# A change to a kernel

A Trainium2 kernel in raw Bass. Each change is traced through the code before it is run; then its result is given, and at the end why.

## The inputs

From the reference program:

~~~python
D_MODEL = 1024
BATCH = 1
SEQ = 512
DEPTH = 2
N_MEM = 256
D_HYENA = 256
RW_HEADS = 6
RW_HEAD_DIM = 64
D_RWKV = RW_HEADS * RW_HEAD_DIM
GDN_HEADS = 6
GDN_HEAD_DIM = 64
D_GDN = GDN_HEADS * GDN_HEAD_DIM
D_MIX = D_HYENA + D_RWKV + D_GDN
HY_SHORT = 3
HY_BANDS = 16
HY_EMB = 1 + 2 * HY_BANDS
HY_FFN = 64
HY_FAST_DECAY = 0.3
HY_SLOW_DECAY = 1.5
HY_TARGET = 1e-2
RW_LORA_W = 64
RW_LORA_A = 64
RW_LORA_G = 128
RW_DECAY_SCALE = 0.606531
RW_GN_EPS = 64e-5
GDN_SHORT = 3
GDN_CHUNK = 64
XA_HEADS = 4
XA_HEAD_DIM = D_MODEL // XA_HEADS
D_FF = 2816
NORM_EPS = 1e-6
HY_COLS = 3 * D_HYENA
RW_COLS = 3 * D_RWKV + 2 * RW_LORA_W + 2 * RW_LORA_A + RW_LORA_G
GDN_COLS = 4 * D_GDN + 4 * GDN_HEADS
IN_COLS = HY_COLS + RW_COLS + GDN_COLS
kernel_name = "hybrid_hyena_rwkv7_gdn_encoder"
~~~

The reference program's inputs, by name, type and shape:

~~~text
x: float32 [1, 512, 1024]
mem: float32 [1, 256, 1024]
norm_ffn1: float32 [2, 1024]
ffn1_w1: float32 [2, 1024, 2816]
ffn1_w3: float32 [2, 1024, 2816]
ffn1_w2: float32 [2, 2816, 1024]
norm_mix: float32 [2, 1024]
w_in: float32 [2, 1024, 3864]
w_out: float32 [2, 1024, 1024]
hy_conv_w: float32 [2, 3, 768]
hy_conv_b: float32 [2, 768]
hy_freq: float32 [2, 64]
hy_w1: float32 [2, 33, 64]
hy_b1: float32 [2, 64]
hy_w2: float32 [2, 64, 64]
hy_b2: float32 [2, 64]
hy_w3: float32 [2, 64, 512]
hy_decay: float32 [2, 512]
hy_bias: float32 [2, 256]
rw_mu_prev: float32 [2, 1536]
rw_mu_next: float32 [2, 1536]
rw_w_lora: float32 [2, 2, 64, 384]
rw_w0: float32 [2, 2, 384]
rw_a_lora: float32 [2, 2, 64, 384]
rw_a0: float32 [2, 2, 384]
rw_g_lora: float32 [2, 128, 384]
rw_k_k: float32 [2, 384]
rw_k_a: float32 [2, 384]
rw_r_k: float32 [2, 384]
rw_gn_w: float32 [2, 384]
rw_gn_b: float32 [2, 384]
gdn_conv_w: float32 [2, 3, 1152]
gdn_a_log: float32 [2, 2, 6]
gdn_dt_bias: float32 [2, 2, 6]
gdn_norm_w: float32 [2, 64]
norm_xattn: float32 [2, 1024]
xa_wq: float32 [2, 1024, 1024]
xa_wk: float32 [2, 1024, 1024]
xa_wv: float32 [2, 1024, 1024]
xa_wo: float32 [2, 1024, 1024]
mem_norm: float32 [1024]
norm_ffn2: float32 [2, 1024]
ffn2_w1: float32 [2, 1024, 2816]
ffn2_w3: float32 [2, 1024, 2816]
ffn2_w2: float32 [2, 2816, 1024]
norm_final: float32 [1024]
~~~

## The kernel

This version passes the check below. Parts that the changes do not touch are left out, as marked.

~~~python
from contextlib import ExitStack
import numpy as np
import concourse.bass as bass
from concourse import mybir
F32 = mybir.dt.float32
F32R = mybir.dt.float32r
ALU = mybir.AluOpType
ACT = mybir.ActivationFunctionType
P = 128
D_MODEL, SEQ, DEPTH, N_MEM, D_FF = 1024, 512, 2, 256, 2816
KT = D_MODEL // P
TT = SEQ // P
FB = D_FF // P
HY_C = 2
PAIRS = 3
# ... lines 16 to 20 left out
XA_HEADS, XA_DIM = 4, 256
# ... lines 22 to 27 left out
U_FFN_UP = 0
U_FFN_DOWN = FB
N_FFN = FB + FB // 2
U_LORA = N_FFN
U_FILTER = U_LORA + 2
U_HYENA = U_FILTER + 1
U_DFT = U_HYENA + 2 * HY_C
U_RWKV = U_DFT + 4
U_GDN = U_RWKV + 2 * PAIRS
U_WOUT = U_GDN + 2 * PAIRS
U_XQ = U_WOUT + KT // 2
U_XK = U_XQ + KT // 2
U_XV = U_XK + KT // 2
U_XO = U_XV + KT // 2
U_FFN2 = U_XO + KT // 2
U_PAD = U_FFN2 + N_FFN
UNITS = U_PAD + U_PAD % 2
S_FFN1 = 0
S_WOUT = S_FFN1 + N_FFN
S_XQ = S_WOUT + KT // 2
S_XO = S_XQ + KT // 2
S_FFN2 = S_XO + KT // 2
SPLIT_UNITS = S_FFN2 + N_FFN
assert SPLIT_UNITS % 2 == 0
A_FFN1, A_WOUT, A_XQ, A_XO, A_FFN2 = range(5)
# ... lines 53 to 69 left out
C_MEM, C_FINAL = 0, KT
_n = 0
K_ID = _cols(P)
K_ONES = _cols(P)
# ... lines 74 to 81 left out
def shape_constants():
# ... lines 83 to 89 left out
    for d in range(2):
# ... lines 91 to 93 left out
        at = K_RWTRI + d * 2 * P
# ... lines 95 to 99 left out
        for m in range(LEVELS):
            b = 2 ** m
            target, source = (row, col) if d == 0 else (col, row)
            ok = (target // (2 * b) == source // (2 * b)) & (target // b % 2 == 1) & (source // b % 2 == 0)
# ... lines 104 to 127 left out
        self.sem, self.per = sem, per
    def at(self, it, k):
        return it * self.per + k
def trunk_program(nc, xT, memT, units, cols, gcols, consts, out, dump=None, layers=DEPTH):
    ctx = ExitStack()
    with ctx:
# ... lines 134 to 141 left out
        def sig(name, per=1):
            return Signal(ctx.enter_context(nc.semaphore(name)), per)
        x = sb("x", [P, KT, SEQ])
        h = sb("h", [P, KT, SEQ])
        memn = sb("memn", [P, KT, N_MEM])
# ... lines 147 to 150 left out
        gc = sb("gcols_sb", [P, 2 * KT])
        cl = sb("cl", [P, N_COLS])
        clj = sb("clj", [P, RWC])
        eps = sb("eps", [P, 2])
# ... lines 155 to 162 left out
        bank = [psum[:, i, :] for i in range(8)]
        ident = kon[:, K_ID:K_ID + P]
        ones = kon[:, K_ONES:K_ONES + P]
# ... lines 166 to 175 left out
        at = [0]
# ... lines 177 to 186 left out
        sq = carve(KT, SEQ)
        std = carve(SEQ)
        rstd = carve(SEQ)
        at[0] = 0
# ... lines 191 to 200 left out
        at[0] = 0
        gx, ge, gl = (carve(TT, 2 * HEADS) for _ in range(3))
        gtok = carve(TT, 2 * HEADS)
        at[0] = 0
# ... lines 205 to 210 left out
        at[0] = 0
# ... lines 212 to 215 left out
        at[0] = 4 * SEQ + TT * 512 * 2 + 512 + 256 + 2 * TT * 256
# ... lines 217 to 221 left out
        at[0] = 0
# ... lines 223 to 238 left out
        at[0] = late
# ... lines 240 to 246 left out
        at[0] = 0
# ... lines 248 to 264 left out
        at[0] = late + 8 * TT * 2 * P
        gs1, gs2, gr1, gr2 = (carve(SEQ) for _ in range(4))
        at[0] = 0
        qT = carve(KT, SEQ)
        kmT = carve(KT, N_MEM)
        vm = carve(2, D_MODEL)
        prob = carve(TT, N_MEM)
# ... lines 272 to 274 left out
        at[0] = FB * SEQ + 4 * UNIT
# ... lines 276 to 280 left out
        x_in = sig("inputs_loaded")
        lay_cols = sig("layer_columns_ready")
        J = {n: sig("joined_" + n, 4 * k) for n, k in
             dict(start=1, ffn=1, norm=1, lora=1, filter=1, hyena=1, dft=1, rwkv=1, gdn=1, proj=1, attn=1,
                  layer=1).items()}
        n_sq, n_sum, n_std = (sig(n, k) for n, k in
                                      (("squares_ready", KT), ("square_sum_ready", 1), ("std_ready", 1)))
# ... lines 288 to 293 stand in the diff
        ga_t, ga_g = sig("gate_rows_ready", 1), sig("gate_sums_ready", 1)
        fl_ps, fl_arg, fl_h = sig("filter_layer_ready", 2), sig("filter_argument_ready", 2), sig("filter_sine_ready", 2)
        fl_out, fl_e, fl_k, fl_abs, fl_sum, fl_s = (sig(n, k) for n, k in (
            ("filter_taps_ready", TT), ("filter_window_ready", TT), ("filter_windowed", TT), ("filter_abs_ready", TT),
            ("filter_sum_ready", 1), ("filter_sum_copied", 1)))
        hy_ps, hy_base, hy_cv = sig("hyena_projected", 3 * 2), sig("hyena_base_ready", 3 * 2), sig("hyena_u_ready", 2)
        hy_tp = sig("hyena_u_turned", 2)
# ... lines 301 to 327 left out
        pj_done = sig("projection_added", 4)
# ... lines 329 to 335 left out
        def tap(eng, where, what):
            if dump is not None:
# ... lines 338 to 340 left out
        def settle(eng):
            eng.sem_inc(passed.sem, 1)
        def join(eng, name, it, k, idle=False):
            s = J[name]
            if idle:
                eng.sem_inc(s.sem, 1)
            else:
                eng.drain().then_inc(s.sem, 1)
            eng.wait_ge(s.sem, s.at(it, 4 * k))
            settle(eng)
# ... lines 351 to 354 left out
        def _(sp):
            sp.dma_start(kon[:, :], consts).then_inc(consts_in.sem, 16)
            sp.dma_start(cols_all[:, :, :], cols).then_inc(consts_in.sem, 16)
            sp.dma_start(gc[:, :], gcols).then_inc(consts_in.sem, 16)
            sp.dma_start(sc[:, 8192:8192 + KT * N_MEM].rearrange("p (a b) -> p a b", a=KT), memT).then_inc(x_in.sem, 16)
            sp.dma_start(x[:, :, :], xT).then_inc(x_in.sem, 16)
            with sp.Fori(0, layers * UNITS // 2, 1) as n2:
                n = n2 * 2
# ... lines 363 to 369 stand in the diff
        def _(pe):
# ... lines 371 to 382 stand in the diff
                for k in range(KT):
                    last = mm(dst, w[:, k, :], src[:, k, 0:width], start=k == 0, stop=k == KT - 1)
                last.then_inc(done.sem, 1)
            def products(dst, w_h, w_l, a_h, a_l, start=False, stop=False):
                mm(dst, w_h, a_h, start=start, stop=False)
                mm(dst, w_h, a_l, start=False, stop=False)
                return mm(dst, w_l, a_h, start=False, stop=stop)
            def two_blocks(b, dsts, a_h, a_l, source=None):
                wh, wl = (w[b].rearrange("p (m k c) -> p m k c", m=2, k=KT) for w in (w_hi, w_lo))
                for k in range(KT):
                    if source is not None:
                        pe.wait_ge(as_lo.sem, as_lo.at(source, k + 1))
# ... lines 395 to 398 left out
            def ffn(l, which, n0, source):
                with pe.Fori(0, FB // 2, 1) as j:
                    it = (l * 2 + which) * (FB // 2) + j
                    for s in range(2):
                        pe.wait_ge(ws_lo.sem, ws_lo.at(l, n0 + s + 1) + j * 2)
                        pe.wait_ge(f_u.sem, it * 2 + (s + 1))
                        two_blocks((n0 + s) % 2, [bank[2 * s + m][:, :] for m in range(2)], a_hi, a_lo,
                                   None if s else l * SPLIT_SOURCES + source).then_inc(ws_done.sem, 1)
                n0 += FB
# ... lines 408 to 414 left out
                pe.wait_ge(ws_lo.sem, ws_lo.at(l, n0 + 1))
                down(n0, range(4, 8), (0,), first=True)
                pe.wait_ge(f_u.sem, ((l * 2 + which) + 1) * FB + 2)
                down(n0, range(4), (0,), first=True)
                down(n0, range(8), (1,)).then_inc(ws_done.sem, 1)
                with pe.Fori(0, 4, 1) as j:
                    for s in range(2):
                        pe.wait_ge(ws_lo.sem, ws_lo.at(l, n0 + s + 2) + j * 2)
                        down(n0 + 1 + s, range(8), (0, 1)).then_inc(ws_done.sem, 1)
                pe.wait_ge(ws_lo.sem, ws_lo.at(l, n0 + 10))
                down(n0 + 9, range(8), (0, 1)).then_inc(ws_done.sem, 1)
                pe.wait_ge(ws_lo.sem, ws_lo.at(l, n0 + 11))
                wh, wl = (w[n0 % 2].rearrange("p (k c) -> p k c", k=2) for w in (w_hi, w_lo))
                for m in range(KT):
                    for k in range(2):
# ... lines 430 to 435 stand in the diff
                for m, (unit, half) in enumerate(((U_LORA, 0), (U_LORA, 1), (U_LORA + 1, 0))):
                    project(bank[m][:, :], unit % 2, half, h, l, unit, lo_ps)
                w = ring[(U_LORA + 1) % 2][:, KT * P:KT * P + KT * 24].rearrange("p (k c) -> p k c", k=KT)
                for t in range(TT):
                    for k in range(KT):
                        last = mm(bank[3][:, t * 24:t * 24 + 24], h[:, k, t * P:(t + 1) * P], w[:, k, :],
                                  start=k == 0, stop=k == KT - 1)
# ... lines 443 to 455 left out
            def hyena_filter(l):
                w = ring[U_FILTER % 2]
                pe.wait_ge(full[(U_FILTER) % 2].sem, landed(l, U_FILTER))
                settle(pe)
# ... lines 460 to 462 left out
                settle(pe)
# ... lines 464 to 469 left out
                for t in range(TT):
                    pe.wait_ge(fl_abs.sem, fl_abs.at(l, t + 1))
                    last = mm(bank[6][:, :], ones, filt_e[:, t, :], start=t == 0, stop=t == TT - 1)
# ... lines 473 to 475 left out
            def hyena(l):
                for c in range(HY_C):
                    for m in range(3):
                        unit = U_HYENA + 2 * c + m // 2
                        project(bank[4 * c + m][:, :], unit % 2, m % 2, h, l, unit, hy_ps)
# ... lines 481 to 487 left out
                for part, flt in ((0, kplus), (1, kminus)):
                    unit = U_DFT + part
                    pe.wait_ge(full[(unit) % 2].sem, landed(l, unit))
                    w = ring[unit % 2][:, :].rearrange("p (t f) -> p t f", t=TT)
                    for f in range(TT):
                        for half, src in ((0, utok), (1, flt)):
                            for t in range(TT):
                                last = mm(bank[4 * part + f][:, half * 256:half * 256 + 256], w[:, t, f * P:(f + 1) * P],
                                          src[:, t, :], start=t == 0, stop=t == TT - 1)
# ... lines 497 to 501 left out
                for c in range(HY_C):
                    for part, src in ((0, prA), (1, prB)):
                        w = ring[(U_DFT + part) % 2][:, :].rearrange("p (f t) -> p f t", f=TT)
                        for f in range(TT):
                            last = mm(bank[c][:, :], src[:, f, c * P:(c + 1) * P], w[:, f, :],
# ... lines 507 to 535 left out
            def scan(turn, A, R, V, LK, MB, MK, Bt, Kt_, Zs, Ts, Us):
                s = scan_sig
                pe.wait_ge(s["z0"].sem, s["z0"].at(turn, 1))
                for c in range(TT):
                    for d in range(2):
# ... lines 541 to 543 left out
                        for hh in range(2):
                            r = slice(hh * HD, hh * HD + HD)
                            g = 2 * d + hh
                            last = mm(bank[2 * d + hh][:, 0:HD], A[d](t)[r, :], Zs[d][r, :], start=True, stop=LK is None)
                            if LK is not None:
# ... lines 549 to 560 left out
                    for d in range(2):
                        t = c if d == 0 else TT - 1 - c
                        pe.wait_ge(s["u"][d].sem, s["u"][d].at(turn, c + 1))
                        if c < TT - 1:
                            for hh in range(2):
                                r = slice(hh * HD, hh * HD + HD)
                                last = mm(bank[6 + d][r, P:P + HD], Bt[d](t)[:, r], Us[d][:, r], start=True, stop=Kt_ is None)
                                if Kt_ is not None:
                                    last = mm(bank[6 + d][r, P:P + HD], Kt_[d][:, t, r], V[:, t, r], start=False, stop=True)
                            last.then_inc(s["zps"][d].sem, 1)
                        for hh in range(2):
# ... lines 572 to 574 left out
                            mm(o, Us[d][:, r], MB[g](t), start=False, stop=MK is None)
                            if MK is not None:
                                mm(o, V[:, t, r], MK[g](t), start=False, stop=True)
            def rwkv(l, j):
# ... lines 579 to 614 left out
                for n, (src, b) in enumerate(((BTt[0], 4), (KTt[0], 5), (vT, 1), (BTt[1], 6), (KTt[1], 7))):
# ... lines 616 to 619 left out
                    for t in range(TT):
                        last = pe.transpose(bank[b][:, t * P:(t + 1) * P], src[:, t * P:(t + 1) * P], ident)
                    last.then_inc(rw_tp.sem, 1)
                for d in range(2):
                    for n in range(4):
                        src = (BTt, KTt)[n // 2][d]
# ... lines 626 to 629 left out
                        for e in range(2):
                            t = 2 * (n % 2) + e
                            for hh in range(2):
                                r = slice(hh * HD, hh * HD + HD)
                                last = mm(bank[4 * hh + n][:, e * 256:(e + 1) * 256], src[r, t * P:(t + 1) * P],
# ... lines 635 to 650 left out
            def gdn(l, j):
                it = l * PAIRS + j
                pe.wait_ge(gd_sel.sem, gd_sel.at(it, 1))
                settle(pe)
# ... lines 655 to 672 left out
                for n, src in enumerate((gkT, gvT)):
                    if n:
                        pe.wait_ge(gd_silu.sem, gd_silu.at(it, 3))
                    for t in range(TT):
                        last = pe.transpose(bank[7 - n][:, t * P:(t + 1) * P], src[:, t * P:(t + 1) * P], ident)
# ... lines 678 to 690 left out
                settle(pe)
                invert(turn_of(l, 1, j), [lambda t, g=g: GL[g][:, t, :] for g in range(4)])
                pe.wait_ge(gd_scan.sem, gd_scan.at(it, 1))
                settle(pe)
# ... lines 695 to 700 left out
                mm(bank[0][:, :], bones, gs1[:, :], start=True, stop=True).then_inc(gd_fin[2].sem, 1)
                join(pe, "gdn", it, 1)
            def projections(l, which, n0, source, a_low):
                with pe.Fori(0, 2, 1) as j:
                    it = (l * 3 + which) * 2 + j
                    for s in range(2):
                        pe.wait_ge(ws_lo.sem, ws_lo.at(l, n0 + s + 1) + j * 2)
# ... lines 708 to 713 stand in the diff
                for m in range(KT):
                    if m >= 4:
                        pe.wait_ge(xk_done.sem, xk_done.at(l, m - 3))
                    project(bank[m % 4][:, 0:N_MEM], (U_XK + m // 2) % 2, m % 2, memn, l, U_XK + m // 2, xk_ps, N_MEM)
                    if m % 2:
                        used()
                for n in range(4):
                    pe.wait_ge(full[(U_XV + n) % 2].sem, landed(l, U_XV + n))
# ... lines 722 to 731 stand in the diff
                        for b in range(2):
                            last = mm(bank[t // 2][:, (t % 2) * 256:(t % 2 + 1) * 256], qT[:, 2 * a + b, t * P:(t + 1) * P],
                                      kmT[:, 2 * a + b, :], start=b == 0, stop=b == 1)
                        last.then_inc(at_s.sem, 1)
                    pe.wait_ge(at_n.sem, at_n.at(l, a + 1))
                    for m in range(2):
                        for t in range(TT):
# ... lines 739 to 744 left out
                                      start=m == 0, stop=m == 1)
                        last.then_inc(at_o.sem, 1)
                    pe.wait_ge(at_od.sem, at_od.at(l, 2 * a + 2))
                    settle(pe)
                join(pe, "attn", l * 2 + 1, 1)
                projections(l, 2, S_XO, A_XO, a_lo)
            pe.sem_inc(free.sem, 2)
# ... lines 752 to 763 stand in the diff
                with pe.Fori(0, PAIRS, 1) as j:
                    rwkv(l, j)
# ... lines 766 to 787 stand in the diff
                if inner is not None:
                    A(u_hi[n % 2], inner, ACT.Copy)
                A(w_hi[n % 2], ring[unit % 2][:, :], ACT.Copy).then_inc(ws_hi.sem, 1)
            def source_hi(l, source, src, normed=None):
                for t in range(KT):
                    if normed is not None:
# ... lines 794 to 801 stand in the diff
                    A(sil[s], bank[2 * s][:, :], ACT.Silu).then_inc(f_sil.sem, 1)
                with act.Fori(0, FB // 2 - 1, 1) as j:
                    for s in range(2):
                        silu((l * 2 + which) * (FB // 2) + j, s, j)
                        unit_hi(l, n0 + s + 2, unit + s + 2, j)
                for s in range(2):
                    silu((l * 2 + which) * (FB // 2) + (FB // 2 - 1), s, FB // 2 - 1)
                    unit_hi(l, n0 + FB + s, unit + FB + s, inner=u[:, 2 * s:2 * s + 2, :])
                n0, unit = n0 + FB, unit + FB
                with act.Fori(0, 4, 1) as j:
                    for s in range(2):
# ... lines 813 to 822 stand in the diff
                    act.wait_ge(lo_ps.sem, lo_ps.at(l, m + 1))
                    if m == 0:
                        act.wait_ge(ga_a.sem, ga_a.at(l, 1))
                    A(dst[:, :], bank[m][:, :], ACT.Copy, scale=lora_c0[:, m:m + 1]).then_inc(lo_base.sem, 1)
                act.wait_ge(lo_done.sem, lo_done.at(l, 3))
                A(lwT[:, :], lwT[:, :], ACT.Tanh)
                A(lgT[:, :], lgT[:, :], ACT.Sigmoid)
                act.wait_ge(ga_b.sem, ga_b.at(l, 1))
                A(beta[:, :, :], bank[3][:, 0:TT * 24].rearrange("p (t c) -> p t c", t=TT)[:, :, 12:24], ACT.Sigmoid)
                A(ge[:, :, :], ge[:, :, :], ACT.Exp, scale=-1.0)
                A(nega[:, :], cl[:, C_ALOG:C_ALOG + 12], ACT.Exp)
                act.drain()
                A(gl[:, :, :], ge[:, :, :], ACT.Ln, bias=1.0).then_inc(ga_c.sem, 1)
# ... lines 836 to 840 left out
            def hyena_filter(l):
# ... lines 842 to 846 left out
                for t in range(TT):
                    A(filt_e[:, t, :], w[:, 640:1152], ACT.Exp, scale=kon[:, K_NEGT + t:K_NEGT + t + 1]).then_inc(fl_e.sem, 1)
# ... lines 849 to 854 left out
            def hyena(l):
                for c in range(HY_C):
                    for m, dst in enumerate((hx0[c], hx1, hv)):
# ... lines 858 to 861 left out
                        A(dst[:, :], bank[4 * c + m][:, :], ACT.Identity, bias=cl[:, col + 9 + m:col + 10 + m],
                          scale=cl[:, col + 3 * m + 1:col + 3 * m + 2]).then_inc(hy_base.sem, 1)
# ... lines 864 to 883 left out
            def rwkv(l, j):
                it = l * PAIRS + j
                def base(n, m, dst):
                    act.wait_ge(rw_ps.sem, rw_ps.at(it, n))
                    A(dst[:, :], bank[m][:, :], ACT.Copy, scale=rwc[:, m:m + 1]).then_inc(rw_base.sem, 1)
                act.wait_ge(rw_cols.sem, rw_cols.at(it, 1))
                for d in range(2):
                    act.wait_ge(rw_ps.sem, rw_ps.at(it, 3 + d))
                    A(aT[d][:, :], bank[4 + d][:, :], ACT.Sigmoid, bias=clj[:, 6 + d:7 + d])
# ... lines 893 to 898 left out
                for d in range(2):
                    A(kd[d][:, :], aT[d][:, :], ACT.Identity, bias=rwc[:, 3:4], scale=clj[:, 9:10])
                base(6, 1, kT)
                for d in range(2):
# ... lines 903 to 906 left out
                    A(Pinc[d][:, :, :], gi, ACT.Exp, scale=-RW_DECAY_SCALE).then_inc(rw_exp.sem, 1)
                    A(Pinv[d][:, :, :], gi, ACT.Exp, scale=RW_DECAY_SCALE).then_inc(rw_exp.sem, 1)
                    A(Pexc[d][:, :, :], gx_, ACT.Exp, scale=-RW_DECAY_SCALE).then_inc(rw_exp.sem, 1)
                    A(lastP[:, d, :], gi[:, :, last_t], ACT.Exp, scale=-RW_DECAY_SCALE)
                    A(firstP[:, d, :], gx_[:, :, first_t], ACT.Exp, scale=RW_DECAY_SCALE).then_inc(rw_exp.sem, 1)
                base(7, 0, rT)
                act.wait_ge(rw_nrm.sem, rw_nrm.at(it, 1))
                A(tmpB[:, :], bank[3][:, :], ACT.Sqrt, bias=eps[:, 0:1]).then_inc(rw_std.sem, 1)
# ... lines 915 to 923 left out
                A(tmpB[:, :], bank[1][:, :], ACT.Sqrt, bias=eps[:, 1:2], scale=1.0 / HD).then_inc(rw_gstd.sem, 1)
                join(act, "rwkv", it, 1)
            def gdn(l, j):
                it = l * PAIRS + j
                def base(m, dst):
                    act.wait_ge(gd_ps.sem, gd_ps.at(it, m + 1))
                    A(dst[:, :], bank[m][:, :], ACT.Copy, scale=clj[:, 3 * m + 1:3 * m + 2]).then_inc(gd_base.sem, 1)
# ... lines 931 to 949 left out
                for n in range(2):
                    act.wait_ge(gd_nrm.sem, gd_nrm.at(it, n + 1))
                    A((gr2, gr1)[n][:, :], bank[4 + n][:, :], ACT.Sqrt, bias=eps[:, 0:1]).then_inc(gd_std.sem, 1)
# ... lines 953 to 965 left out
                A(gr1[:, :], bank[0][:, :], ACT.Sqrt, bias=eps[:, 0:1], scale=1.0 / HD).then_inc(gd_fin[3].sem, 1)
                join(act, "gdn", it, 1)
            def attention(l):
                projections(l, 1, S_XQ, U_XQ)
                for m in range(KT):
                    act.wait_ge(xk_ps.sem, xk_ps.at(l, m + 1))
                    A(kmT[:, m, :], bank[m % 4][:, 0:N_MEM], ACT.Copy).then_inc(xk_done.sem, 1)
# ... lines 973 to 978 stand in the diff
                    for t in range(TT):
                        A(prob[:, t, :], bank[t // 2][:, (t % 2) * 256:(t % 2 + 1) * 256], ACT.Exp, bias=nmx[:, t:t + 1],
                          scale=XA_DIM ** -0.5, accum_out=psm[:, t:t + 1]).then_inc(at_e.sem, 1)
                    for m in range(2):
                        act.wait_ge(at_tp.sem, at_tp.at(l, 2 * a + m + 1))
                        A(probT[:, m, :], bank[2 + m][:, :], ACT.Copy).then_inc(at_pt.sem, 1)
                    for b in range(2):
                        act.wait_ge(at_o.sem, at_o.at(l, 2 * a + b + 1))
                        A(oT[:, 2 * a + b, :], bank[4 + b][:, :], ACT.Copy).then_inc(at_od.sem, 1)
                join(act, "attn", l * 2 + 1, 1)
                source_hi(l, A_XO, oT)
                projections(l, 2, S_XO, U_XO)
            act.wait_ge(consts_in.sem, 48)
# ... lines 992 to 1004 stand in the diff
                hyena(l)
                with act.Fori(0, PAIRS, 1) as j:
                    rwkv(l, j)
# ... lines 1008 to 1040 stand in the diff
            def unit_lo(l, n, unit, later=0, inner=None):
                dve.wait_ge(ws_hi.sem, ws_hi.at(l, n + 1) + later * 2)
                if inner is not None:
                    tt_(u_lo[n % 2], inner, u_hi[n % 2].bitcast(F32), ALU.subtract)
                tt_(w_lo[n % 2], ring[unit % 2][:, :], w_hi[n % 2].bitcast(F32), ALU.subtract)
                dve.drain().then_inc(free.sem, 1)
                dve.sem_inc(ws_lo.sem, 1)
# ... lines 1048 to 1054 stand in the diff
                    tt_(dst, sil[s], bank[2 * s + 1][:, :], ALU.mult).then_inc(f_u.sem, 1)
                with dve.Fori(0, FB // 2 - 1, 1) as j:
                    for s in range(2):
                        gated((l * 2 + which) * (FB // 2) + j, s, u[:, bass.ds(j * 2 + s, 1), :].rearrange("p a n -> p (a n)"))
                        unit_lo(l, n0 + s + 2, unit + s + 2, j)
                for s in range(2):
                    gated((l * 2 + which) * (FB // 2) + (FB // 2 - 1), s, u[:, FB - 2 + s, :])
                    unit_lo(l, n0 + FB + s, unit + FB + s, inner=u[:, 2 * s:2 * s + 2, :])
                n0, unit = n0 + FB, unit + FB
                with dve.Fori(0, 4, 1) as j:
                    for s in range(2):
                        unit_lo(l, n0 + 2 + s, unit + 2 + s, j, u[:, bass.ds(j * 4 + (2 * s + 4), 2), :])
# ... lines 1067 to 1073 stand in the diff
                dve.drain()
                return stt(dst[:, 0:SEQ - 1], ps[:, 1:SEQ], nxt, dst[:, 0:SEQ - 1], ALU.mult, ALU.add)
            def lora(l):
                ts_(lora_c0[:, :], cl[:, C_LMU:C_LMU + 3], -1.0, 1.0, ALU.mult, ALU.add)
                dve.drain()
                tt_(lora_c0[:, :], lora_c0[:, :], cl[:, C_LMU + 3:C_LMU + 6], ALU.subtract).then_inc(ga_a.sem, 1)
                for m, dst in enumerate((lwT, laT, lgT)):
# ... lines 1081 to 1083 left out
                tt_(gx[:, :, :], bank[3][:, 0:TT * 24].rearrange("p (t c) -> p t c", t=TT)[:, :, 0:12],
                    over(cl[:, C_DT:C_DT + 12], TT), ALU.add)
                dve.drain()
                stt(ge[:, :, :], gx[:, :, :], -1.0, gx[:, :, :], ALU.mult, ALU.max).then_inc(ga_b.sem, 1)
                dve.wait_ge(ga_c.sem, ga_c.at(l, 1))
                stt(gtok[:, :, :], gx[:, :, :], 0.0, gl[:, :, :], ALU.max, ALU.add)
                dve.drain()
                stt(gtok[:, :, :], gtok[:, :, :], -1.0, over(nega[:, :], TT), ALU.mult, ALU.mult).then_inc(ga_e.sem, 1)
                join(dve, "lora", l, 1)
            def hyena_filter(l):
                for n in range(2):
                    dve.wait_ge(fl_ps.sem, fl_ps.at(l, n + 1))
                    q = slice(0, HY_FFN)
                    ts_(filt_arg[q, :], bank[n][q, :], cl[q, C_FILT + 1 + n:C_FILT + 2 + n], cl[q, C_FILT:C_FILT + 1], ALU.add, ALU.mult)
                    dve.drain()
                    ts_(filt_k[q, :], filt_arg[q, :], 0.15915494309189535, ROUND_MAGIC, ALU.mult, ALU.add)
# ... lines 1100 to 1102 left out
                    stt(filt_arg[q, :], filt_k[q, :], -TWO_PI_HI, filt_arg[q, :], ALU.mult, ALU.add)
                    dve.drain()
                    stt(filt_arg[q, :], filt_k[q, :], -TWO_PI_LO, filt_arg[q, :], ALU.mult, ALU.add)
# ... lines 1106 to 1116 left out
                tt_(filt_rn[:, :], filt_sum[:, 0:256], filt_sum[:, 256:512], ALU.add)
                tt_(kplus[:, :, :], filt[:, :, 0:256], filt[:, :, 256:512], ALU.add)
# ... lines 1119 to 1122 left out
                for k_ in (kplus, kminus):
                    stt(k_[:, :, :], k_[:, :, :], 1.0 / SEQ, over(filt_rn[:, :], TT), ALU.mult, ALU.mult)
                join(dve, "filter", l, 1)
            def hyena(l):
# ... lines 1127 to 1145 left out
                tt_(prB[:, :, :], prB[:, :, :], prT[:, :, :], ALU.add).then_inc(sp_pr.sem, 1)
                dve.drain()
                for c in range(HY_C):
                    dve.wait_ge(sp_y.sem, sp_y.at(l, c + 1))
                    stt(hyo[c], hu[c][:, :], cl[:, C_HY + 13 * c + 12:C_HY + 13 * c + 13], bank[c][:, :], ALU.mult, ALU.add)
# ... lines 1151 to 1153 left out
            def invert(turn):
                s = iv
                for g in range(4):
                    dve.wait_ge(s["half"].sem, s["half"].at(turn, g + 1))
                    tt_(XT[g][:, :, :], Y[g][:, :, :], over(ident, TT), ALU.add).then_inc(s["xt"].sem, 1)
                for m in range(LEVELS - 1):
# ... lines 1160 to 1163 left out
                    for g in range(4):
                        dve.wait_ge(s["xtps"].sem, s["xtps"].at(turn, 4 * m + g + 1))
                        tt_(XT[g][:, :, :], bank[4 + g][:, :].rearrange("p (a b) -> p a b", a=TT), XT[g][:, :, :],
                            ALU.add).then_inc(s["xt"].sem, 1)
            def rwkv(l, j):
# ... lines 1169 to 1171 left out
                for d in range(2):
                    dve.wait_ge(rw_ps.sem, rw_ps.at(it, 1 + d))
                    tt_(sg[d][:, :, :], bank[6 + d][:, :].rearrange("p (a b) -> p a b", a=TT),
                        over(small[:, 384 + d * P:384 + (d + 1) * P], TT), ALU.add).then_inc(rw_w0.sem, 1)
# ... lines 1176 to 1184 left out
                stt(rk[:, :], rT[:, :], clj[:, 10:11], kT[:, :], ALU.mult, ALU.mult).then_inc(rw_rk.sem, 1)
# ... lines 1186 to 1218 left out
                for c in range(TT):
# ... lines 1220 to 1222 left out
                    for d in range(2):
                        if c < TT - 1:
                            f = fac[:, d, c:c + 1] if d == 0 else fac[:, d, TT - 2 - c:TT - 1 - c]
                            dve.wait_ge(s["zps"][d].sem, s["zps"][d].at(turn_of(l, 0, j), c + 1))
                            tt_(Z[d][:, :], Z[d][:, :], bank[6 + d][:, P:P + HD], ALU.add)
# ... lines 1228 to 1230 left out
                tt_(yo[:, :], bank[4][:, :], tmpB[:, :], ALU.add).then_inc(rw_fin[1].sem, 1)
                dve.wait_ge(rw_fin[2].sem, rw_fin[2].at(it, 1))
                stt(yo[:, :], bank[0][:, :], -1.0 / HD, yo[:, :], ALU.mult, ALU.add)
# ... lines 1234 to 1238 left out
                stt(yo[:, :], yo[:, :], clj[:, 11:12], tmpB[:, :], ALU.mult, ALU.mult)
                dve.drain()
                stt(yo[:, :], yo[:, :], clj[:, 12:13], bv[:, :], ALU.add, ALU.add)
# ... lines 1242 to 1244 left out
            def gdn(l, j):
# ... lines 1246 to 1259 left out
                for n, (dst, r_, f) in enumerate(((gkT, gr2, 1.0), (gqT, gr1, HD ** -0.5))):
# ... lines 1261 to 1263 left out
                    stt(dst[:, :], dst[:, :], f, r_[:, :], ALU.mult, ALU.mult).then_inc(gd_qk.sem, 1)
# ... lines 1265 to 1272 left out
                for c in range(TT):
# ... lines 1274 to 1283 left out
                    for d in range(2):
                        if c < TT - 1:
# ... lines 1286 to 1288 left out
                            stt(GZ[d][:, :], GZ[d][:, :], EG[d][:, t, last_t:last_t + 1], bank[6 + d][:, P:P + HD],
                                ALU.mult, ALU.add).then_inc(s["z"][d].sem, 1)
                dve.wait_ge(gd_fin[5].sem, gd_fin[5].at(it, 1))
                tt_(go[:, :], bank[4][:, :], gs2[:, :], ALU.add)
# ... lines 1293 to 1297 left out
                stt(go[:, :], go[:, :], cl[:, C_GNW:C_GNW + 1], gr1[:, :], ALU.mult, ALU.mult)
# ... lines 1299 to 1301 left out
            def projections(l, which, n0, unit):
                def blocks(n):
                    for m in range(2 * n, 2 * n + 2):
                        if m % 2 == 0:
                            dve.wait_ge(ws_done.sem, ws_done.at(l, n0 + n + 3))
                        if which == 1:
                            ts_(qT[:, m, :], bank[m % 4][:, :], 1.0, None, ALU.mult).then_inc(pj_done.sem, 1)
                        else:
                            tt_(x[:, m, :], bank[m % 4][:, :], x[:, m, :], ALU.add).then_inc(pj_done.sem, 1)
# ... lines 1311 to 1322 stand in the diff
                    for b in range(2):
                        dve.tensor_reduce(nmx[:, 2 * b:2 * b + 2], bank[b][:, :].rearrange("p (t c) -> p t c", t=2),
                                          mybir.AxisListType.X, ALU.max)
                    dve.drain()
                    ts_(nmx[:, :], nmx[:, :], -(XA_DIM ** -0.5), None, ALU.mult).then_inc(at_mx.sem, 1)
                    dve.wait_ge(at_e.sem, at_e.at(l, TT * (a + 1)))
                    dve.reciprocal(rsm[:, :], psm[:, :])
# ... lines 1330 to 1332 left out
                    last.then_inc(at_n.sem, 1)
                join(dve, "attn", l * 2 + 1, 1)
                for t in range(KT):
                    low(l, A_XO, oT, t)
                projections(l, 2, S_XO, U_XO)
            dve.sem_inc(f_u.sem, 2)
            dve.sem_inc(pj_done.sem, 4)
# ... lines 1340 to 1351 stand in the diff
                with dve.Fori(0, PAIRS, 1) as j:
# ... lines 1353 to 1369 stand in the diff
            def rwkv(l, j):
                it = l * PAIRS + j
                pool.tensor_copy(clj[:, 0:RWC], cl[:, bass.ds(j * RWC + C_RW, RWC)])
                pool.drain()
                tt_(rwc[:, 0:3], clj[:, 0:3], clj[:, 3:6], ALU.add)
                ts_(rwc[:, 3:4], clj[:, 9:10], -1.0, 1.0, ALU.mult, ALU.add)
                pool.drain()
                ts_(rwc[:, 0:3], rwc[:, 0:3], -1.0, 1.0, ALU.mult, ALU.add).then_inc(rw_cols.sem, 1)
# ... lines 1378 to 1386 left out
            def gdn(l, j):
# ... lines 1388 to 1390 left out
                for dst, src in ((gcj, gsum), (btj, beta)):
                    for d in range(2):
                        pool.tensor_copy(dst[:, :, 2 * d:2 * d + 2], src[:, :, bass.ds(j * 2 + d * HEADS, 2)])
                pool.drain()
                ts_(nbj[:, :, :], btj[:, :, :], -1.0, 0.0, ALU.mult, ALU.add)
# ... lines 1396 to 1402 left out
                for n, (dst, src) in enumerate(((gs2, gkT), (gs1, gqT))):
                    pool.wait_ge(gd_silu.sem, gd_silu.at(it, 2))
                    tt_(dst[:, :], src[:, :], src[:, :], ALU.mult).then_inc(gd_sq.sem, 1)
# ... lines 1406 to 1421 left out
                pool.drain().then_inc(gd_scan.sem, 1)
                join(pool, "gdn", it, 1)
            pool.memset(eps[:, 0:1], NORM_EPS)
            pool.memset(eps[:, 1:2], RW_GN_EPS)
            pool.wait_ge(consts_in.sem, 48)
            join(pool, "start", 0, 1)
            join(pool, "norm", 0, 1, idle=True)
# ... lines 1429 to 1438 stand in the diff
                        join(pool, "dft", l, 1, idle=True)
                        with pool.Fori(0, PAIRS, 1) as j:
                            rwkv(l, j)
# ... lines 1442 to 1455 stand in the diff
def weight_units(a, l):
    out = np.zeros((UNITS, P, UNIT), np.float32)
    half = KT * P
    for which, base in ((1, U_FFN_UP), (2, U_FFN2)):
        out[base:base + FB, :, :half] = tiles_of(a[f"ffn{which}_w1"][l])
        out[base:base + FB, :, half:] = tiles_of(a[f"ffn{which}_w3"][l])
        w2 = a[f"ffn{which}_w2"][l].reshape(FB // 2, 2, P, D_MODEL)
# ... lines 1463 to 1491 left out
    for name, base in (("w_out", U_WOUT), ("xa_wq", U_XQ), ("xa_wk", U_XK), ("xa_wo", U_XO)):
# ... lines 1493 to 1522 left out
        at = C_RW + RWC * j
# ... lines 1524 to 1539 left out
def kernel(**inputs):
# ... lines 1541 to 1549 left out
    return o.transpose(1, 0, 2).reshape(1, D_MODEL, SEQ).transpose(0, 2, 1)
~~~

## The check

Each version is built for the chip and then run in the instruction-level simulator with its race detector on. The run must end, and the outputs must be finite and agree with the reference within bounds. A version can fail by a data race, a semaphore race, a deadlock, NaN or inf, wrong values, a read of memory that it has not written, or a refusal by the build. The simulator fills memory that was never written with NaN and refuses most reads of bytes that still belong to an earlier tile. The race detector takes semaphore waits and drains, with what follows from them, as order. Queue order serves between TensorE's matmuls and transposes, except in the row-tile case below; on another engine it does not order a compute instruction's write after an earlier compute instruction's read, whatever the distance. It also counts as data races, when nothing orders them, two engines on one PSUM bank and 32-partition quadrant, reads included; two matmuls from different row tiles of one tiling mode into one bank and quadrant; and two Pool instructions in which different Q7 cores both read or both write the same 16 partitions, the cores being counted from each operand's start partition. A wait on an engine's compute instruction covers its earlier compute instructions. Most reads of SBUF or PSUM bytes last written under another tensor's name are refused, padding included.

## Change 1, to the kernel above

~~~diff
--- before.py
+++ after.py
@@ -288,6 +288,7 @@
         xv_ps = sig("mem_values_ready")
         f_sil, f_u, f_dn = sig("silu_ready", 2), sig("inner_ready", 2), sig("ffn_down_ready", KT)
         ws_hi, ws_lo, ws_done = (sig(n, SPLIT_UNITS) for n in ("unit_hi_ready", "unit_lo_ready", "unit_products_done"))
+        x_up = sig("x_updated", KT)
         as_f, as_hi, as_lo = (sig(n, KT) for n in ("normed_ready", "source_hi_ready", "source_lo_ready"))
         lo_ps, lo_base, lo_done = sig("lora_products_ready", 4), sig("lora_base_ready", 3), sig("lora_shifted", 3)
         ga_a, ga_b, ga_c, ga_d, ga_e, ga_f = (sig(f"gate_step{i}", 1) for i in range(6))
@@ -363,7 +364,7 @@
                 for s in range(2):
                     sp.wait_ge(free.sem, n + (s + 1))
                     sp.dma_start(ring[s][:, :], units[bass.ds(n + s, 1), :, :].rearrange("a p n -> (a p) n")).then_inc(full[s].sem, 16)
-            sp.wait_ge(J["norm"].sem, J["norm"].at(4 * layers + 2, 0))
+            sp.wait_ge(J["norm"].sem, J["norm"].at(layers + 2, 0))
             sp.dma_start(out, h[:, :, :]).then_inc(stored.sem, 16)
             sp.wait_ge(stored.sem, 16)
         @block.tensor
@@ -371,12 +372,11 @@
             mm = pe.matmul
             def used(n=1):
                 pe.drain().then_inc(free.sem, n)
-            def norm(it, src_sq, n_tok):
-                for t in range(KT):
-                    pe.wait_ge(n_sq.sem, n_sq.at(it, t + 1))
-                    last = mm(bank[7][:, 0:n_tok], ones, src_sq[:, t, 0:n_tok], start=t == 0, stop=t == KT - 1)
-                last.then_inc(n_sum.sem, 1)
-                join(pe, "norm", it, 1)
+            def square_sum(it, t, b, n_tok=SEQ):
+                pe.wait_ge(n_sq.sem, n_sq.at(it, t + 1))
+                last = mm(bank[b][:, 0:n_tok], ones, sq[:, t, 0:n_tok], start=t == 0, stop=t == KT - 1)
+                if t == KT - 1:
+                    last.then_inc(n_sum.sem, 1)
             def project(dst, slot, half, src, l, unit, done, width=SEQ):
                 w = ring[slot][:, half * KT * P:(half + 1) * KT * P].rearrange("p (k c) -> p k c", k=KT)
                 pe.wait_ge(full[(unit) % 2].sem, landed(l, unit))
@@ -430,6 +430,10 @@
                         last = products(bank[m][:, :], wh[:, k, m * P:(m + 1) * P], wl[:, k, m * P:(m + 1) * P],
                                         u_hi[n0 % 2][:, k, :], u_lo[n0 % 2][:, k, :], stop=k == 1)
                     last.then_inc(f_dn.sem, 1)
+                    if m >= 2:
+                        square_sum(l * 4 + 2 + 3 * which, m - 2, 0)
+                square_sum(l * 4 + 2 + 3 * which, KT - 2, 0)
+                square_sum(l * 4 + 2 + 3 * which, KT - 1, 0)
                 pe.drain().then_inc(ws_done.sem, 1)
                 join(pe, "ffn", l * 2 + which, 1)
             def lora(l):
@@ -708,6 +712,9 @@
                         pe.wait_ge(pj_done.sem, it * 4 + (2 * s + 2))
                         two_blocks((n0 + s) % 2, [bank[2 * s + m][:, :] for m in range(2)], a_hi, a_low,
                                    None if s else l * SPLIT_SOURCES + source).then_inc(ws_done.sem, 1)
+                if which != 1:
+                    for t in range(KT):
+                        square_sum(l * 4 + 3 + which // 2, t, 4)
                 join(pe, "proj", l * 3 + which, 1)
             def attention(l):
                 projections(l, 1, S_XQ, A_XQ, a_lo)
@@ -722,10 +729,10 @@
                     w = ring[(U_XV + n) % 2][:, :].rearrange("p (k c) -> p k c", k=KT)
                     for mt in range(2):
                         for k in range(KT):
-                            last = mm(bank[4 + n][:, mt * 256:(mt + 1) * 256], memn[:, k, mt * P:(mt + 1) * P], w[:, k, :],
+                            mm(bank[4 + n][:, mt * 256:(mt + 1) * 256], memn[:, k, mt * P:(mt + 1) * P], w[:, k, :],
                                       start=k == 0, stop=k == KT - 1)
                     used()
-                last.then_inc(xv_ps.sem, 1)
+                pe.sem_inc(xv_ps.sem, 1)
                 join(pe, "attn", l * 2, 1)
                 for a in range(XA_HEADS):
                     for t in range(TT):
@@ -752,12 +759,15 @@
             pe.sem_inc(ws_done.sem, 2)
             pe.wait_ge(consts_in.sem, 48)
             join(pe, "start", 0, 1)
-            norm(0, sq, N_MEM)
+            for t in range(KT):
+                square_sum(0, t, 0, N_MEM)
+            join(pe, "norm", 0, 1)
+            for t in range(KT):
+                square_sum(1, t, 0)
             with pe.Fori(0, layers, 1) as l:
                 join(pe, "layer", l, 1)
-                norm(l * 4 + 1, sq, SEQ)
                 ffn(l, 0, S_FFN1, A_FFN1)
-                norm(l * 4 + 2, sq, SEQ)
+                join(pe, "norm", l + 1, 1)
                 lora(l)
                 hyena_filter(l)
                 hyena(l)
@@ -766,22 +776,27 @@
                 with pe.Fori(0, PAIRS, 1) as j:
                     gdn(l, j)
                 projections(l, 0, S_WOUT, A_WOUT, a_lo)
-                norm(l * 4 + 3, sq, SEQ)
                 attention(l)
-                norm(l * 4 + 4, sq, SEQ)
                 ffn(l, 1, S_FFN2, A_FFN2)
-            norm(4 * layers + 1, sq, SEQ)
+            join(pe, "norm", layers + 1, 1)
         @block.scalar
         def _(act):
             A = act.activation
-            def norm(it, src, n_tok, l=None, source=None):
+            def squares(it, src, n_tok, updated=None):
                 for t in range(KT):
+                    if updated is not None:
+                        act.wait_ge(updated[0].sem, updated[1] + t + 1)
+                        settle(act)
                     A(sq[:, t, 0:n_tok], src[:, t, :], ACT.Square).then_inc(n_sq.sem, 1)
+            def norm(it, b, n_tok, joined=None, l=None, source=None, n=None, unit=None):
                 act.wait_ge(n_sum.sem, n_sum.at(it, 1))
-                A(std[:, 0:n_tok], bank[7][:, 0:n_tok], ACT.Sqrt, bias=eps[:, 0:1], scale=1.0 / D_MODEL).then_inc(n_std.sem, 1)
+                A(std[:, 0:n_tok], bank[b][:, 0:n_tok], ACT.Sqrt, bias=eps[:, 0:1], scale=1.0 / D_MODEL).then_inc(n_std.sem, 1)
                 if source is not None:
+                    unit_hi(l, n, unit)
+                    unit_hi(l, n + 1, unit + 1)
                     source_hi(l, source, sq, {A_FFN1: 0, A_XQ: 1, A_FFN2: 2}[source])
-                join(act, "norm", it, 1)
+                else:
+                    join(act, "norm", joined, 1)
             def unit_hi(l, n, unit, later=0, inner=None):
                 act.wait_ge(full[unit % 2].sem, landed(l, unit, later))
                 act.wait_ge(ws_done.sem, ws_done.at(l, n + 1) + later * 2)
@@ -794,8 +809,6 @@
                         act.wait_ge(as_f.sem, as_f.at(l * 3 + normed, t + 1))
                     A(a_hi[:, t, :], src[:, t, :], ACT.Copy).then_inc(as_hi.sem, 1)
             def ffn(l, which, n0, unit, source):
-                unit_hi(l, n0, unit)
-                unit_hi(l, n0 + 1, unit + 1)
                 def silu(it, s, later):
                     act.wait_ge(ws_done.sem, ws_done.at(l, n0 + s + 3) + later * 2)
                     act.wait_ge(f_u.sem, it * 2 + (s + 1))
@@ -813,10 +826,13 @@
                         unit_hi(l, n0 + 2 + s, unit + 2 + s, j, u[:, bass.ds(j * 4 + (2 * s + 4), 2), :])
                 act.wait_ge(f_u.sem, ((l * 2 + which) + 1) * FB + 2)
                 unit_hi(l, n0 + 10, unit + 10, inner=u[:, 20:22, :])
+                squares(l * 4 + 2 + 3 * which, x, SEQ, (x_up, x_up.at(l * 2 + which, 0)))
                 join(act, "ffn", l * 2 + which, 1)
             def projections(l, which, n0, unit):
-                for n in range(KT // 2):
+                for n in range((1, 2, 2)[which], KT // 2):
                     unit_hi(l, n0 + n, unit + n)
+                if which != 1:
+                    squares(l * 4 + 3 + which // 2, x, SEQ, (pj_done, (l * 3 + which) * KT + 4))
                 join(act, "proj", l * 3 + which, 1)
             def lora(l):
                 for m, dst in enumerate((lwT, laT, lgT)):
@@ -973,6 +989,8 @@
                 act.wait_ge(xv_ps.sem, xv_ps.at(l, 1))
                 for n in range(4):
                     A(vm[:, :, n * 256:(n + 1) * 256], bank[4 + n][:, :].rearrange("p (m c) -> p m c", m=2), ACT.Copy)
+                unit_hi(l, S_XO, U_XO)
+                unit_hi(l, S_XO + 1, U_XO + 1)
                 join(act, "attn", l * 2, 1)
                 for a in range(XA_HEADS):
                     act.wait_ge(at_mx.sem, at_mx.at(l, a + 1))
@@ -992,13 +1010,15 @@
             act.wait_ge(x_in.sem, 32)
             join(act, "start", 0, 1)
             mem_in = sc[:, 8192:8192 + KT * N_MEM].rearrange("p (a b) -> p a b", a=KT)
-            norm(0, mem_in, N_MEM)
+            squares(0, mem_in, N_MEM)
+            norm(0, 0, N_MEM, 0)
+            squares(1, x, SEQ)
             with act.Fori(0, layers, 1) as l:
                 join(act, "layer", l, 1)
-                norm(l * 4 + 1, x, SEQ, l, A_FFN1)
+                norm(l * 4 + 1, 0, SEQ, None, l, A_FFN1, S_FFN1, U_FFN_UP)
                 ffn(l, 0, S_FFN1, U_FFN_UP, A_FFN1)
                 tap(act, 'x_ffn1', x)
-                norm(l * 4 + 2, x, SEQ)
+                norm(l * 4 + 2, 0, SEQ, l + 1)
                 tap(act, 'h_mix', h)
                 lora(l)
                 hyena_filter(l)
@@ -1008,33 +1028,35 @@
                 with act.Fori(0, PAIRS, 1) as j:
                     gdn(l, j)
                 tap(act, 'y', y)
+                unit_hi(l, S_WOUT, U_WOUT)
                 source_hi(l, A_WOUT, y)
                 projections(l, 0, S_WOUT, U_WOUT)
                 tap(act, 'x_mix', x)
-                norm(l * 4 + 3, x, SEQ, l, A_XQ)
+                norm(l * 4 + 3, 4, SEQ, None, l, A_XQ, S_XQ, U_XQ)
                 attention(l)
                 tap(act, 'x_xa', x)
-                norm(l * 4 + 4, x, SEQ, l, A_FFN2)
+                norm(l * 4 + 4, 4, SEQ, None, l, A_FFN2, S_FFN2, U_FFN2)
                 ffn(l, 1, S_FFN2, U_FFN2, A_FFN2)
                 tap(act, 'x_ffn2', x)
-            norm(4 * layers + 1, x, SEQ)
+            norm(4 * layers + 1, 0, SEQ, layers + 1)
         @block.vector
         def _(dve):
             tt_, ts_, stt = dve.tensor_tensor, dve.tensor_scalar, dve.scalar_tensor_tensor
-            def norm(it, src, dst, gain, n_tok, l=None, source=None):
+            def norm(it, src, dst, gain, n_tok, joined=None, l=None, source=None, n=None, unit=None):
                 dve.wait_ge(n_std.sem, n_std.at(it, 1))
                 dve.reciprocal(rstd[:, 0:n_tok], std[:, 0:n_tok])
                 dve.drain()
                 if source is None:
                     for t in range(KT):
                         stt(dst[:, t, :], src[:, t, :], gain(t), rstd[:, 0:n_tok], ALU.mult, ALU.mult)
+                    join(dve, "norm", joined, 1)
                 else:
+                    unit_lo(l, n, unit)
                     for t in range(KT):
                         stt(sq[:, t, :], src[:, t, :], gain(t), rstd[:, 0:n_tok], ALU.mult, ALU.mult).then_inc(as_f.sem, 1)
                         if t:
                             low(l, source, sq, t - 1)
                     low(l, source, sq, KT - 1)
-                join(dve, "norm", it, 1)
             def low(l, source, src, t):
                 dve.wait_ge(as_hi.sem, as_hi.at(l * SPLIT_SOURCES + source, t + 1))
                 tt_(a_lo[:, t, :], src[:, t, :], a_hi[:, t, :].bitcast(F32), ALU.subtract).then_inc(as_lo.sem, 1)
@@ -1048,7 +1070,6 @@
             def layer_gain(n):
                 return lambda t: cl[:, C_NORM + n * KT + t:C_NORM + n * KT + t + 1]
             def ffn(l, which, n0, unit):
-                unit_lo(l, n0, unit)
                 unit_lo(l, n0 + 1, unit + 1)
                 def gated(it, s, dst):
                     dve.wait_ge(f_sil.sem, f_sil.at(it, s + 1))
@@ -1067,7 +1088,7 @@
                 unit_lo(l, n0 + 10, unit + 10, inner=u[:, 20:22, :])
                 for m in range(KT):
                     dve.wait_ge(f_dn.sem, f_dn.at(l * 2 + which, m + 1))
-                    stt(x[:, m, :], bank[m][:, :], 0.5, x[:, m, :], ALU.mult, ALU.add)
+                    stt(x[:, m, :], bank[m][:, :], 0.5, x[:, m, :], ALU.mult, ALU.add).then_inc(x_up.sem, 1)
                 join(dve, "ffn", l * 2 + which, 1)
             def taps(dst, ps, prev, nxt):
                 stt(dst[:, 1:SEQ], ps[:, 0:SEQ - 1], prev, dst[:, 1:SEQ], ALU.mult, ALU.add)
@@ -1311,12 +1332,15 @@
                 for n in range(KT // 2):
                     if n >= 2:
                         blocks(n - 2)
-                    unit_lo(l, n0 + n, unit + n)
+                    if n >= (1, 1, 2)[which]:
+                        unit_lo(l, n0 + n, unit + n)
                 blocks(KT // 2 - 2)
                 blocks(KT // 2 - 1)
                 join(dve, "proj", l * 3 + which, 1)
             def attention(l):
                 projections(l, 1, S_XQ, U_XQ)
+                unit_lo(l, S_XO, U_XO)
+                unit_lo(l, S_XO + 1, U_XO + 1)
                 join(dve, "attn", l * 2, 1)
                 for a in range(XA_HEADS):
                     dve.wait_ge(at_s.sem, at_s.at(l, TT * (a + 1)))
@@ -1340,12 +1364,12 @@
             dve.wait_ge(consts_in.sem, 48)
             join(dve, "start", 0, 1)
             mem_in = sc[:, 8192:8192 + KT * N_MEM].rearrange("p (a b) -> p a b", a=KT)
-            norm(0, mem_in, memn, lambda t: gc[:, C_MEM + t:C_MEM + t + 1], N_MEM)
+            norm(0, mem_in, memn, lambda t: gc[:, C_MEM + t:C_MEM + t + 1], N_MEM, 0)
             with dve.Fori(0, layers, 1) as l:
                 join(dve, "layer", l, 1)
-                norm(l * 4 + 1, x, h, layer_gain(0), SEQ, l, A_FFN1)
+                norm(l * 4 + 1, x, h, layer_gain(0), SEQ, None, l, A_FFN1, S_FFN1, U_FFN_UP)
                 ffn(l, 0, S_FFN1, U_FFN_UP)
-                norm(l * 4 + 2, x, h, layer_gain(1), SEQ)
+                norm(l * 4 + 2, x, h, layer_gain(1), SEQ, l + 1)
                 lora(l)
                 hyena_filter(l)
                 hyena(l)
@@ -1353,17 +1377,18 @@
                     rwkv(l, j)
                 with dve.Fori(0, PAIRS, 1) as j:
                     gdn(l, j)
+                unit_lo(l, S_WOUT, U_WOUT)
                 for t in range(KT):
                     low(l, A_WOUT, y, t)
                 projections(l, 0, S_WOUT, U_WOUT)
-                norm(l * 4 + 3, x, h, layer_gain(2), SEQ, l, A_XQ)
+                norm(l * 4 + 3, x, h, layer_gain(2), SEQ, None, l, A_XQ, S_XQ, U_XQ)
                 attention(l)
-                norm(l * 4 + 4, x, h, layer_gain(3), SEQ, l, A_FFN2)
+                norm(l * 4 + 4, x, h, layer_gain(3), SEQ, None, l, A_FFN2, S_FFN2, U_FFN2)
                 ffn(l, 1, S_FFN2, U_FFN2)
                 if UNITS > U_PAD:
                     dve.wait_ge(full[U_PAD % 2].sem, landed(l, U_PAD))
                     dve.sem_inc(free.sem, 1)
-            norm(4 * layers + 1, x, h, lambda t: gc[:, C_FINAL + t:C_FINAL + t + 1], SEQ)
+            norm(4 * layers + 1, x, h, lambda t: gc[:, C_FINAL + t:C_FINAL + t + 1], SEQ, layers + 1)
         @block.gpsimd
         def _(pool):
             tt_, ts_ = pool.tensor_tensor, pool.tensor_scalar
@@ -1429,10 +1454,9 @@
             with pool.Fori(0, layers, 1) as l:
                 pool.tensor_copy(cl[:, :], cols_all[:, bass.ds(l, 1), :].rearrange("p a n -> p (a n)"))
                 join(pool, "layer", l, 1)
-                join(pool, "norm", l * 4 + 1, 1, idle=True)
                 for which in range(2):
                     if which:
-                        join(pool, "norm", l * 4 + 2, 1)
+                        join(pool, "norm", l + 1, 1)
                         join(pool, "lora", l, 1, idle=True)
                         join(pool, "filter", l, 1, idle=True)
                         join(pool, "hyena", l, 1, idle=True)
@@ -1442,14 +1466,12 @@
                         with pool.Fori(0, PAIRS, 1) as j:
                             gdn(l, j)
                         join(pool, "proj", l * 3, 1)
-                        join(pool, "norm", l * 4 + 3, 1, idle=True)
                         join(pool, "proj", l * 3 + 1, 1, idle=True)
                         join(pool, "attn", l * 2, 1, idle=True)
                         join(pool, "attn", l * 2 + 1, 1, idle=True)
                         join(pool, "proj", l * 3 + 2, 1, idle=True)
-                        join(pool, "norm", l * 4 + 4, 1, idle=True)
                     join(pool, "ffn", l * 2 + which, 1, idle=True)
-            join(pool, "norm", 4 * layers + 1, 1, idle=True)
+            join(pool, "norm", layers + 1, 1, idle=True)
 def tiles_of(w):
     n = w.shape[1] // P
     return w.reshape(KT, P, n, P).transpose(2, 1, 0, 3).reshape(n, P, KT * P)
~~~

### Trace

1. Hunks in order.
 - New semaphore `x_up`, KT=8 per use.
 - SP's final wait becomes `J["norm"].at(layers + 2, 0)`.
 - PE `norm` becomes `square_sum(it, t, b, n_tok)`: reads `sq`, writes `bank[b]`, signals `n_sum`.
 - The PE ffn tail interleaves `square_sum` into bank 0; PE projections 0 and 2 put it in bank 4.
 - `xv_ps` moves from the matmul to `pe.sem_inc` after the last `used()`.
 - PE main: `norm` joins only at 0, l+1 and layers+1.
 - ACT `norm` splits into `squares` and `norm`; the first `unit_hi` calls move into `norm`, before `source_hi(A_WOUT)`, and into attention.
 - DVE mirrors that with `unit_lo`; `stt(x...)` signals `x_up`.
 - Pool drops the idle norm joins.

2. Norm join counts. Each join adds 4. Indices are 0, then l+1 (1, 2), then 3 for layers=2. PE, ACT, DVE and Pool each call exactly these: sourced norms pass `joined=None`, and Pool has 0, `l + 1`, `layers + 1`. SP waits for (2+2)*4=16, and four joins by four engines give 16. The counts agree.

3. Square iterations. ffn uses `l*4+2+3*which`: l=0 gives 2 and 5; l=1 gives 6 and 9. Projections use `l*4+3+which//2`: 3, 4, then 7, 8. Before the loop: 0 and 1. Norms read 0, then 1,2,3,4, 5,6,7,8, and last 4*2+1=9. Each index has eight `n_sq`, one `n_sum` and one `n_std`, in the same order on PE, ACT and DVE.

4. `updated` thresholds. `x_up.at(l*2+which,0)+t+1` gives 1..8, 9..16 and so on, one per `stt(x[:, m])`. For projections, `pj_done` starts at 4 and gains 8 per projection, so `(l*3+which)*8+4+t+1` is the increment for block t. Values are 5..12 for the first, 21..28 for which=2. Exact.

5. Does bank 0 collide in the ffn tail? At m=2 PE calls `square_sum(...,0,0)`. It waits for `n_sq` 1, which ACT raises after `x_up` 1, raised by DVE's read of bank 0. So bank 0 is read before `start=True` clears it. At m=7, t=5 is added; t=6 and 7 follow the loop. DVE then reads only banks 1..7. A `first_mm` clears bits only in its own bank, as the Trainium skill's PSUM page states, so down sums elsewhere survive. No cycle: DVE's `stt` m=0 needs only `f_dn` 1, issued earlier by PE.

6. Bank 4 in projections. Products use banks 0..3. Before which=0, bank 4 is last read in gdn, closed by the gdn join; before which=2, by ACT's `oT` copy, closed by `at_od` and the attn join. ACT's Sqrt on bank 4 comes after `n_sum`, and PE next uses bank 4 in XV or in the ffn down part, both behind chains through ACT's later `ws_hi`. Bank 0 after norm l*4+1: PE's first ffn matmul waits for `ws_lo`, which needs `ws_hi`, incremented after the Sqrt on ACT. Ordered.

7. Is `sq` (offset 0, 4096 floats) safe where it overlaps `u`? The carve of `u` is left out; `at[0] = FB * SEQ + 4 * UNIT` suggests offset 0. In the tail ACT's `squares` write there. DVE reads of `u` precede its `x_up` increments, and ACT's own `inner` reads precede the `ws_hi` that DVE waits for, so the wait on `x_up` covers both. PE reads only `u_hi` and `u_lo`. Write after read on ACT is therefore ordered through DVE.

8. The removed join after sourced norms: does DVE `gated` overwrite `sq`, `std` or `rstd` too early? DVE's `low` reads raise `as_lo`; the first `two_blocks` waits for as_lo 1..8; its `ws_done` leads to ACT silu, `f_sil`, then `gated`. ACT's `source_hi` reads are covered because the last `low` waits for as_hi 8. The same chain through `ws_done` n0+3 guards `qT[:, m]`, also at offset 0, against `sq`. PE's square reads precede `n_sum`, hence DVE's `stt` into `sq`.

9. Unit accounting. ACT which=0: one early, loop from 1. which=1: two in `norm`, loop from 2. which=2: two in attention, loop from 2. DVE: 1, 1, 2 early, loop from (1,1,2). ffn: ACT both in `norm`; DVE one in `norm` and `n0 + 1` in ffn. Every unit appears once, in order.

10. `free` with two producers. SP needs unit+1 of `free` (start 2), so U_XO can land before XV's fourth unit is freed. Could DVE's `unit_lo(S_XO)` increment beside PE's? ACT's `unit_hi(S_XO)` follows its wait on `xv_ps`, and that is now `sem_inc` after the last `used()` drain. DVE waits for the resulting `ws_hi`. So PE's increment comes first; the moved signal closes it. The drain also covers the XV matmuls that ACT reads from banks 4..7. The PSUM page says a bare increment is no completion signal, but that drain waits for idle.

11. Hang by the early units? `unit_hi(S_XO+1)` needs ws_done S_XO+2, which all four XQ products give, and U_XO+1 landed, which needs only freed XV. DVE blocks in `unit_lo(S_XO)` before its attn join, but PE's K and V phase needs only ACT (`xk_done`) and SP's loads (`full`). In `norm`, ACT's second `unit_hi` needs ring slots that DVE freed in the preceding stage. No cycle.

12. Early `w_hi`/`w_lo` in attention against `kmT`, `vm`, `prob`. Those carves reach 9216 floats, below the 11264 of `u`, which is live together with the split weights. `oT` was already read by DVE while ACT wrote `w_hi` in the old order without a join. The lines for `probT`, `oT` and `w_hi` are left out; nothing printed shows an overlap.

13. Remaining data. `y` and `oT` reads by ACT and DVE precede `pj_done`, so projection squares cannot clobber them even if shared. Pool's next `cl` copy follows the second ffn join, after all gain reads. The initial `squares(1)` follows the norm-0 join, so neither `sq` nor bank 0 is still in use.

14. Weighing: no printed line leaves an unordered access or a mismatched count. The riskiest new accesses are DVE's early frees in attention, closed by `pe.sem_inc(xv_ps.sem, 1)` after the drain, and the `sq` writes over `u`, closed by `x_up`. Residual doubt lies in the hidden carves. The forecast is a pass.

Verdict before the run: it passes the check (chance of passing: 85 in 100).

### Result

The version passed the check.

## Why change 1 passed

A near version failed with a semaphore race:

~~~text
SemaphoreRace: DVE (I-6523) increments semaphore 102:unit_used from 74 to 75 and is not ordered after SP (I-7231)'s wait for it >= 74, which can be met by PE (I-2976) (incremented it to 74) and also by this update: on hardware the wait may pass after either.
~~~

From that version to this one:

~~~diff
--- before.py
+++ after.py
@@ -730,8 +730,8 @@
                     for mt in range(2):
                         for k in range(KT):
-                            last = mm(bank[4 + n][:, mt * 256:(mt + 1) * 256], memn[:, k, mt * P:(mt + 1) * P], w[:, k, :],
+                            mm(bank[4 + n][:, mt * 256:(mt + 1) * 256], memn[:, k, mt * P:(mt + 1) * P], w[:, k, :],
                                       start=k == 0, stop=k == KT - 1)
                     used()
-                last.then_inc(xv_ps.sem, 1)
+                pe.sem_inc(xv_ps.sem, 1)
                 join(pe, "attn", l * 2, 1)
                 for a in range(XA_HEADS):
~~~

The fragile place is `free` (`unit_used`), a counter that two engines raise. `used()` on PE raises it after each projected unit, and `unit_lo` on DVE raises it by `dve.drain().then_inc(free.sem, 1)`. SP's `sp.wait_ge(free.sem, n + (s + 1))` means a particular unit only if the increments come in unit order.

The change puts `unit_lo(l, S_XO, U_XO)` on DVE before its attn join, in the same stretch as PE's last K and V releases. DVE's increment follows `ws_hi`, which ACT raises in `unit_hi(l, S_XO, U_XO)`, after `act.wait_ge(xv_ps.sem, ...)`.

In the near version `last.then_inc(xv_ps.sem, 1)` sat on the matmul, so the chain to DVE did not include PE's last `pe.drain().then_inc(free.sem, n)`. The message reports this: DVE's step from 74 to 75 is not ordered after SP's wait for 74, which either PE's or DVE's update can meet. The count names the pair: `free` starts at 2, so the last XV `used()`, for unit 71 of the first layer, makes it 74, and the `unit_lo` of U_XO, unit 72, makes it 75.

`pe.sem_inc(xv_ps.sem, 1)` now stands after that drain and increment, so the chain carries them. The deciding rule is that an increment which a wait did not count, and which could meet that wait in place of one it counted, must be ordered after that wait or after the increments that the wait counted; the near version's message reports a breach of it.

On a chip. No chip run of this version is shown, and a pass in the simulator leaves that open.

The trace in hindsight. The forecast was right, and step 10 decided it: it names the two producers of `free` and the moved signal that orders them. Step 1 is loose where it says "Pool drops the idle norm joins": those at 0 and `layers + 1` stay, as step 2 counts.

Step 12's 9216 floats is right for where the carves it names end: with `qT`, which lies before them, `qT` 8*512=4096, `kmT` 8*256=2048, `vm` 2*1024=2048 and `prob` 4*256=1024 sum to 9216. The lines after `prob` are left out, so 9216 is where `prob` ends, and the group may end later.

Steps 7 and 12 rest on left-out carves, the first by a guess that `u` starts at offset 0. The pass settles for the simulator that no overlap there broke the run.

To carry over. When a change lets a second engine raise a shared counting semaphore earlier, check that its increment is ordered after the first engine's last increment itself, or after the wait that counts that increment, and not merely after the compute instruction before it.
